# A change to a kernel

A Trainium2 kernel in raw Bass. Each change is traced through the code before it is run; then its result is given, and at the end why.

## The inputs

From the reference program:

~~~python
D_MODEL = 2048
BATCH = 1
SEQ = 256
DEPTH = 2
N_A_LAYERS = max(DEPTH // 2, 1)
N_B_LAYERS = DEPTH - N_A_LAYERS
SSM_EXPAND = 2
D_INNER = SSM_EXPAND * D_MODEL
SSM_HEAD_DIM = 64
SSM_HEADS = D_INNER // SSM_HEAD_DIM
SSM_GROUPS = 8
D_STATE = 128
D_CONV = 4
CHUNK = 128
GN = SSM_GROUPS * D_STATE
CONV_DIM = D_INNER + 2 * GN
D_IN_PROJ = D_INNER + CONV_DIM + SSM_HEADS
ATT_HEAD_DIM = 64
ATT_HEADS = D_MODEL // ATT_HEAD_DIM
KV_HEADS = 4
Q_PER_KV = ATT_HEADS // KV_HEADS
Q_WIDTH = ATT_HEADS * ATT_HEAD_DIM
KV_WIDTH = KV_HEADS * ATT_HEAD_DIM
WINDOW = 128
ROT_DIM = ATT_HEAD_DIM // 4
ROPE_THETA = 500000.0
ALPHA = (2.0 * DEPTH) ** 0.25
BETA = (8.0 * DEPTH) ** -0.25
EPS = 1e-5
DEPTH_2 = 1
N_MIXERS = 2
GRID_W = 64
NA_HEADS = 16
NA_HEAD_DIM = D_MODEL // NA_HEADS
WIN_H = 8
WIN_W = 16
ML_PROJ_FACTOR = 2
ML_INNER = ML_PROJ_FACTOR * D_MODEL
ML_HEADS = 4
ML_HEAD_DIM = ML_INNER // ML_HEADS
ML_QKV_BLOCK = 4
ML_CONV_K = 4
ML_CHUNK = 64
MLP_HIDDEN = 4 * D_MODEL
def setup_inputs(seed=0):
    out = dict(first_inputs(seed))
    for name, value in second_inputs(seed + 1).items():
        if name != "x":
            out[name + "_2"] = value
    return out
def setup_inputs(seed=0):
    import zlib
    import numpy as np
    out = dict(_drawn_inputs(seed))
    spreads = {}
    factors = {'a_conv_b': 5.252,
     'a_norm_w': 7.383,
     'kv_b': 8.0,
     'b_q_bias': 8.0,
     'b_sinks': 8.0,
     'norm_mix_2': 7.775,
     'norm_mlp_2': 9.415,
     'na_q_gain_2': 8.0,
     'na_k_gain_2': 8.0,
     'na_rel_bias_2': 2.903}
    for name, (base, spread) in spreads.items():
        noise = np.random.default_rng([zlib.crc32(name.encode()), seed]).standard_normal(out[name].shape)
        drawn = base * np.exp(spread * noise) if base else spread * noise
        out[name] = __import__('jax').numpy.asarray(drawn.astype(out[name].dtype))
    for name, factor in factors.items():
        out[name] = (out[name] * factor).astype(out[name].dtype)
    return out
~~~

## The kernel

This version passes the check below. Parts that the changes do not touch are left out, as marked.

~~~python
from contextlib import ExitStack
import numpy as np
import concourse.bass as bass
from concourse import mybir
F32 = mybir.dt.float32
F32R = mybir.dt.float32r
I32 = mybir.dt.int32
ALU = mybir.AluOpType
ACT = mybir.ActivationFunctionType
AX_X = mybir.AxisListType.X
P = 128
T = 256
TT = T // P
D = 2048
KT = D // P
PANEL = 512
LINE = 4 * PANEL
NB = PANEL // P
RING = 4
UPP = KT // 2
ENTRY_AHEAD = 3
NEG = -1e30
INNER = 2 * D
HD = 64
SSM_HEADS = INNER // HD
GROUPS = 8
HPG = SSM_HEADS // GROUPS
PAIRS = HPG // 2
CONV_DIM = INNER + 2 * GROUPS * P
CONV_TILES = CONV_DIM // P
XS_TILES = INNER // P
B_TILE0, C_TILE0 = XS_TILES, XS_TILES + GROUPS
BC_PANELS = 2 * GROUPS * P // PANEL
Z_BANKS = (0, 4)
SUM_AT, SPREAD_AT, NORMED_AT = 4, 7, 7
LAST_NORMED = 9
FIRST_Y_AT, Y_AT = (4, 5, 6, 7), (1, 3, 5, 7)
FIRST_WEIGHTED_AT = (0, 2, 4, 5, 7)
KCONV = 4
CONV_PANELS = CONV_DIM // PANEL
WIDE0, WIDE1 = BC_PANELS, CONV_PANELS - 1
LN_EPS = 1e-5
RMS_EPS = 1e-6
ALPHA = 4.0 ** 0.25
AH = D // HD
KVH = 4
QPK = AH // KVH
GATE_UNITS = D // PANEL * UPP
AP = AH // 2
PPK = AP // KVH
ASLOTS = 2 * GATE_UNITS + UPP
GATE_AT, WO_AT = GATE_UNITS, 2 * GATE_UNITS
KEYS_AT, PAIR0, STRIDE = UPP + 1, 12, 3
SCORES_AT = [PAIR0 + STRIDE * p for p in range(AP)]
QUERIES_AT = [KEYS_AT + 1] + [at - STRIDE for at in SCORES_AT[1:]]
TURNED_AT = [(at + 4, at + 5) for at in SCORES_AT]
VALUES_SLOT = [at + 6 for at in SCORES_AT]
GATED_AT = [max(VALUES_SLOT[2 * n + 1], GATE_AT + UPP * (n // 2 + 1)) + 1 for n in range(UPP)]
SPLIT_AT = [max(GATED_AT[n] + 1, WO_AT - UPP + n + 1) for n in range(UPP)]
X1_AT = GATE_AT
ROT = HD // 4
HALF = ROT // 2
ROPE_THETA = 500000.0
SWA_SCALE = HD ** -0.5
NH = 16
ND = D // NH
GW = 64
ROWS = T // GW
WW, WH = 16, 8
NA_SCALE = ND ** -0.5
BW = 2 * WW - 1
PADW = 2 * GW
DIAGS = 2 * ROWS - 1
KEPT_DIAGS = DIAGS - 1
HIDDEN = 4 * D
NV_UNITS = D // PANEL * UPP
NSLOTS = NV_UNITS + UPP
TURN_Q, TURN_K = 3, 5
NH_LATE = 3 * NH // 4
KEPT_AT = {NV_UNITS - 1: (0, 1), NV_UNITS: (2, 3), NV_UNITS + 1: (4, 5)}
VALUES_AT = [UPP * (h // 4 + 1) + 2 * (h % 4) + 1 if h < NH_LATE else NV_UNITS + 1 + h - NH_LATE for h in range(NH)]
QUARTERS = HIDDEN // D
X3_LATE = {UPP - 2: 2, UPP - 1: 3}
X3_AT = 0
DOWN_BANKS = (4, 6, 0, 2)
SQUARE_AT = 1
NORM_PIECES = 2 * D // PANEL
HEADS_KEPT, ROOTS = 4, 4
PHASES = [("xbc", CONV_DIM // PANEL, UPP), ("z", GROUPS, UPP), ("out", D // PANEL, 2 * UPP), ("kv", 1, UPP),
          ("q", D // PANEL, UPP), ("gate", D // PANEL, UPP), ("wo", D // PANEL, UPP), ("nq", D // PANEL, UPP),
          ("nk", D // PANEL, UPP), ("nv", D // PANEL, UPP), ("no", D // PANEL, UPP),
          ("mlp", QUARTERS * 8, UPP)]
UNIT0, u = {}, 0
for name, panels, per in PHASES:
    UNIT0[name] = u
    u += panels * per
UNITS = u
class Steps:
    def __init__(self, sem):
        self.sem, self.n, self.dyn = sem, 0, 0
    def done(self, ins):
        ins.then_inc(self.sem, 1)
        self.n += 1
        return self.n + self.dyn
    def wait(self, eng, value):
        eng.wait_ge(self.sem, value)
    def enter(self, i, per):
        self.saved = (self.n, self.dyn, per)
        self.dyn = self.dyn + i * per
    def leave(self, times):
        n, dyn, per = self.saved
        assert self.n - n == per, (self.n - n, per)
        self.n, self.dyn = n + per * times, dyn
SMALL = 14
def program(nc, xT, x, pos, conv_w, conv_b, dt_bias, a_log, d_skip, norm_w, w_in, w_out, kv_w, kv_b, b_in,
            q_bias, sinks, b_out, ln_g, ln_b, ln_gc, ln_bc, gains, q_gain, k_gain, rel_bias, w_qkv, w_o, w1, w2,
            out):
    es = ExitStack()
    with es:
        sems = {}
        def S(name):
            if name not in sems:
                sems[name] = es.enter_context(nc.semaphore(name))
            return sems[name]
        cursor = [16512]
        def place(name, shape, dt=F32, at=None):
            size = 4 * int(np.prod(shape[1:]))
            size = (size + 31) // 32 * 32
            if at is None:
                at = cursor[0]
                cursor[0] += size
            assert at + size <= 229344, (name, at, size)
            return nc.alloc_sbuf_tensor_at(name, list(shape), dt, offset=at)
        def align(to):
            cursor[0] = (cursor[0] + to - 1) // to * to
        ident = place("ident", [P, P])
        ones = place("ones", [P, 1])
        nhalf = place("nhalf", [P, TT * NH])
        g2col = place("g2col", [P, KT])
# ... lines 140 to 171 left out
        R = cursor[0]
# ... lines 173 to 252 left out
        ps = es.enter_context(nc.psum_tensor("ps", [P, 8, PANEL], F32))
        bias_dram = nc.dram_tensor("bias_scratch", [DIAGS * NH, GW, PADW], F32, kind="Internal").ap()
        cum_dram = nc.dram_tensor("cum_scratch", [SSM_HEADS, T], F32, kind="Internal").ap()
        def tile(t, n, k=1):
            if isinstance(n, int):
                v = t[:, n:n + k, :]
            else:
                v = t[:, bass.ds(n, k), :]
            return v.rearrange("p a b -> p (a b)")
        def cols(t, n, w):
            return t[:, n:n + w] if isinstance(n, int) else t[:, bass.ds(n, w)]
        def load_unit(sp, u, dyn, src):
            if u >= RING:
                sp.wait_ge(S("lo_ready"), u + 1 - RING + dyn * 8)
            sp.dma_start(raw[:, u % RING], src).then_inc(S(f"landed{u % RING}"), 16)
        def split_hi(act, u, dyn):
            act.wait_ge(S(f"landed{u % RING}"), 16 * (u // RING + 1) + dyn * (16 * 8 // RING))
            if u >= RING:
                act.wait_ge(S("unit_done"), u + 1 - RING + dyn * 8)
            act.activation(whi[:, u % RING], raw[:, u % RING], ACT.Copy).then_inc(S("hi_ready"), 1)
        def split_lo(dve, u, dyn):
            dve.wait_ge(S("hi_ready"), u + 1 + dyn * 8)
            dve.tensor_tensor(wlo[:, u % RING], raw[:, u % RING], whi[:, u % RING].bitcast(F32),
                              ALU.subtract).then_inc(S("lo_ready"), 1)
# ... lines 277 to 327 left out
        XBC, Z, OUT, KV, Q, GATE = (UNIT0[n] for n in ("xbc", "z", "out", "kv", "q", "gate"))
        WO, NQ, NK, NV, NO, MLP = (UNIT0[n] for n in ("wo", "nq", "nk", "nv", "no", "mlp"))
        END = UNITS
        L_KV, L_Q, L_GATE, L_WO, L_NQ, L_NK, L_NV, L_NO, L_MLP = 0, 1, 5, 9, 13, 17, 21, 25, 29
        ACC_BASE = (CONV_DIM // PANEL // 2 + 2, CONV_DIM // PANEL // 2 + 2)
        def rows2(w):
            return w.rearrange("(u t p) n -> u p t n", t=2, p=P)
        def wait(eng, name, value):
            if not isinstance(value, int) or value > 0:
                eng.wait_ge(S(name), value)
        block = es.enter_context(nc.Block())
# ... lines 339 to 352 left out
            def decay_rows(half):
                if half > 1:
                    sp.wait_ge(S("diff_ready"), 2 * (half - 1))
                src = cum_dram[half * HPG // 2:(half + 1) * HPG // 2, :].rearrange("h t -> (h t)")
                dst = cumb[:, half % 2].rearrange("p h t -> p (h t)")
                sp.dma_start(dst, src.rearrange("(a n) -> a n", a=1).to_broadcast([P, HPG // 2 * T]))\
                    .then_inc(S(f"cumb_in{half % 2}"), 16)
# ... lines 360 to 372 left out
            def stream(first, n, w, col0=0):
                v = rows2(w)
                with sp.Fori(0, n) as i:
                    for c in range(UPP):
                        load_unit(sp, first + c, i, v[c][:, :, bass.ds(i * PANEL + col0, PANEL)])
# ... lines 378 to 439 left out
            def group_sums(i):
                pool.wait_ge(S("sq_ready"), i + 1)
                pool.tensor_tensor(zs[:, 0:2, :].rearrange("p a b -> p (a b)"), zs[:, 0:2, :].rearrange("p a b -> p (a b)"),
                                   zs[:, 2:4, :].rearrange("p a b -> p (a b)"), ALU.add).then_inc(S("sq_half"), 1)
                pool.wait_ge(S("sq_half"), i + 1)
                pool.tensor_tensor(zs[:, 0, :], zs[:, 0, :], zs[:, 1, :], ALU.add).then_inc(S("sq_summed"), 1)
            def group_rstd(i):
                pool.wait_ge(S("ms_read"), i + 1)
                pool.tensor_tensor(rs2[:], ms2[:], nhalf[:, 0:TT], ALU.pow).then_inc(S("rs_ready"), 1)
# ... lines 449 to 454 left out
            def ln_rstd(n):
                for m in range(TT):
                    pool.wait_ge(S("mv_ready"), TT * n + m + 1)
                    v = g.done(pool.tensor_scalar_add(var[:, m:m + 1], mv[:, m, 1:2], LN_EPS))
                    g.wait(pool, v)
                    pool.tensor_tensor(rstd[:, m:m + 1], var[:, m:m + 1], nhalf[:, m:m + 1], ALU.pow)\
                        .then_inc(S("rstd_ready"), 1)
# ... lines 462 to 494 left out
            def neighbour_bias(half, n):
                src = bass.AP(bias_dram.tensor, (n + 1 - half) * NH * GW * PADW + GW - 1,
                              [[PADW - 1, GW], [GW * PADW, NH], [1, GW]])
                pool.dma_start(bias[half * GW:(half + 1) * GW, :, n * GW:(n + 1) * GW], src)\
                    .then_inc(S(f"bias_in{half}"), 16)
# ... lines 500 to 540 left out
        def _(act):
# ... lines 542 to 548 left out
            def load_small(some):
                for dst, src in some:
                    act.dma_start(dst, src).then_inc(S("small_in"), 16)
# ... lines 552 to 565 left out
            def silu(i, t):
                act.wait_ge(S("conv_done"), i + 1)
                v = tile(xbc, t, NB)
                act.activation(v, v, ACT.Silu).then_inc(S("silu_done"), 1)
            def silu_panel(i, t, at=RING - 1):
                for c in range(UPP):
                    split_hi(act, RING + UPP + c, i - 1)
                    if c == at:
                        silu(i - 1, t)
# ... lines 575 to 585 left out
            def low_half(n):
                act.wait_ge(S("unit_done"), UPP * (n + 1))
                act.wait_ge(S("conv_done"), n)
                b = 4 - n % 2 * 4
                act.activation(zs[:], ps[:, b:b + 4, T:2 * T], ACT.Copy).then_inc(S("xbc_low"), 1)
# ... lines 591 to 617 left out
            def group_squares(g):
                act.wait_ge(S("y2_ready"), g + 1)
                act.activation(zs[:].rearrange("p a b -> p (a b)"), tile(xbc, g * NB, NB), ACT.Square)\
                   .then_inc(S("sq_ready"), 1)
            def output_hi(g):
                act.wait_ge(S("y3_ready"), g + 1)
                act.activation(tile(yh, g * NB, NB), tile(xbc, g * NB, NB), ACT.Copy).then_inc(S("yh_ready"), 1)
            act.wait_ge(S("cumc_ready"), 1)
            decays(0)
            for g in range(GROUPS):
                for j in range(UPP):
# ... lines 629 to 631 left out
                    if j == 2 and g > 0:
                        group_squares(g - 1)
                    if j % 2 == 0 and PAIRS * g + j // 2 + 1 < PAIRS * GROUPS:
                        decays(PAIRS * g + j // 2 + 1)
                if g == 0:
                    silu(CONV_PANELS - 1, XS_TILES - NB)
# ... lines 638 to 656 left out
            def scaled(prod, kp, gain, shift):
                act.wait_ge(S("xt_mm"), UPP * (prod // 2) + kp + 1)
                wait(act, "x_ready", UPP * prod + kp - 1 if kp > 1 or prod else 0)
                for n in range(2):
                    k = 2 * kp + n
# ... lines 662 to 672 left out
            def splits(first, n, panel=None):
                with act.Fori(0, n) as i:
                    for c in range(UPP):
                        split_hi(act, first + RING + c, i)
                    if panel:
                        panel(i)
# ... lines 679 to 686 left out
            def gate_silu(n):
                act.wait_ge(S("unit_done"), GATE + (n + 1) * UPP)
                par = (L_GATE + n) % 2
                for e in range(2):
                    last = act.activation(tile(gT, n * NB + 2 * e, 2), ps[:, 2 * par + e, :], ACT.Silu)
                last.then_inc(S(f"acc_free{par}"), 1)
            def keys_by_feature(n):
                act.wait_ge(S("k_mm"), n + 1)
                act.activation(tile(kT, 2 * n, 2), ps[:, 4 + n, :], ACT.Copy).then_inc(S("k_turned"), 1)
            def queries_by_feature(p):
                act.wait_ge(S("q_mm"), p + 1)
                act.activation(qT[:, p % 2, :], ps[:, 6, 0:T], ACT.Copy).then_inc(S("q_turned"), 1)
# ... lines 699 to 705 left out
            def weights_by_key(p, e):
                act.wait_ge(S("pt_ready"), 2 * p + e + 1)
                wait(act, "o_done", p)
                act.activation(PTm[:, e], ps[:, 6, 0:3 * P], ACT.Copy).then_inc(S("pts_ready"), 1)
            def output_kept(p):
                act.wait_ge(S("o_done"), p + 1)
                act.activation(oT[:, p, :], ps[:, 7, (p % 2) * T:(p % 2 + 1) * T], ACT.Copy).then_inc(S("o_read"), 1)
            def gated_hi(n):
                act.wait_ge(S("gated"), n + 1)
                act.activation(xh[:, 2 * n:2 * n + 2, :], oT[:, 2 * n:2 * n + 2, :], ACT.Copy).then_inc(S("og_hi"), 1)
# ... lines 716 to 747 left out
            def rows(dst, n, u0, l0):
                act.wait_ge(S("unit_done"), u0 + (n + 1) * UPP)
                par = (l0 + n) % 2
                for m in range(TT):
                    last = act.activation(dst[:, m, n * PANEL:(n + 1) * PANEL], ps[:, 2 * par + m, :], ACT.Copy)
                last.then_inc(S(f"acc_free{par}"), 1)
# ... lines 754 to 764 left out
            def heads_turned(dst, gain, first):
                for n in range(NH // 2):
                    act.wait_ge(S("nt_mm"), first + n + 1)
                    act.activation(tile(dst, 2 * n, 2), ps[:, 4 + n % 4, :], ACT.Copy, scale=gain[:])\
                       .then_inc(S("nt_turned"), 1)
# ... lines 770 to 785 left out
            def n_weights(h):
                act.wait_ge(S("npt_mm"), h + 1)
                wait(act, "no_mm", h - 1)
                act.activation(nPT[:, h % 2].rearrange("p a b -> p (a b)"), ps[:, 6, :], ACT.Copy)\
                   .then_inc(S("npt_ready"), 1)
# ... lines 791 to 797 left out
            def kept_hi(n):
                act.wait_ge(S("no_read"), 2 * n + 2)
                act.activation(xh[:, 2 * n:2 * n + 2, :], oraw[n][:], ACT.Copy)\
                   .then_inc(S("no_hi"), 1)
# ... lines 802 to 817 left out
                for h, v in enumerate(VALUES_AT):
                    if j == v:
                        n_out(h)
                for h, v in enumerate(VALUES_AT):
                    if j == v - 3:
                        n_exp(h)
                if j >= NV_UNITS and j in KEPT_AT:
                    for n in KEPT_AT[j]:
                        kept_hi(n)
            splits(NO + UPP, 2)
            for c in range(UPP):
                split_hi(act, NO + 3 * UPP + RING + c, 0)
                if 0 < c < UPP - 1:
                    turned(c - 1)
            squares(1)
            turned(UPP - 2)
            turned(UPP - 1)
            def hidden_low(n, dyn):
                act.wait_ge(S("unit_done"), MLP + (n + 1) * UPP + dyn * (8 * UPP))
                b = 4 - n % 2 * 4
                act.activation(rl[:, n % 2], ps[:, b:b + 4, T:2 * T], ACT.Copy).then_inc(S("hidden_low"), 1)
            def hidden_hi(n, dyn):
                act.wait_ge(S("hidden_squared"), n + 1 + dyn * 4)
                act.activation(tile(ah, n * NB, NB), sq[:].rearrange("p a b -> p (a b)"), ACT.Copy)\
                   .then_inc(S("ah_ready"), 1)
            def quarter(q, lastq):
                for n in range(8):
                    for c in range(UPP - RING if lastq and n == 7 else UPP):
                        split_hi(act, MLP + n * UPP + RING + c, q * 8)
                        if c == SQUARE_AT and 0 < n <= 4:
                            hidden_hi(n - 1, q)
                    if n < 4:
                        hidden_low(n, q)
            with act.Fori(0, QUARTERS - 1) as q:
                quarter(q, False)
            quarter(QUARTERS - 1, True)
        @block.tensor
        def _(pe):
            def acc_free(par, k):
                pe.wait_ge(S(f"acc_free{par}"), k + 1)
            acc_free(0, 0)
            for c in range(UPP):
                pe.wait_ge(S("xl_ready"), c // 2 + 1)
                feature_unit(pe, XBC + c, 0, c, 0, xh, xl)
            pe.wait_ge(S("const_ready"), 1)
            pe.wait_ge(S("small_in"), 16 * SMALL)
            pe.matmul(ps[:, 7, 0:XS_TILES], e2[:], d2[:], start=True, stop=True).then_inc(S("dcol_mm"), 1)
            pe.wait_ge(S("wdl_ready"), 1)
            for n, a_ in enumerate((xh, xl)):
                for k in range(KT):
                    last = pe.matmul(ps[:, 4, 0:T], wdr[:, k, :], a_[:, k, :], start=(n == 0 and k == 0),
                                     stop=(n == 1 and k == KT - 1))
            last.then_inc(S("dt_mm"), 1)
            def conv_panel(n):
                acc_free(n % 2, n // 2)
                for c in range(UPP):
                    feature_unit(pe, XBC + UPP * n + c, 0, c, 2 * (n % 2), xh, xl)
            def wide_panel(n):
                if n == WIDE0:
                    pe.wait_ge(S("cumc_ready"), 1)
                elif n == WIDE0 + 1:
                    acc_free(1, n // 2 - 1 + 1)
                else:
                    pe.wait_ge(S("xbc_read"), n - WIDE0 - 1)
                for c in range(UPP):
                    wide_unit(pe, XBC + UPP * n + c, 0, c, 4 - n % 2 * 4)
            conv_panel(1)
            conv_panel(2)
            pe.wait_ge(S("ident_ready"), 1)
            pe.wait_ge(S("dlo_ready"), 1)
            for n, name in enumerate(("dt", "cum")):
                pe.wait_ge(S(name + "_ready"), 1)
                for c in range(2):
                    o = (2 * n + c) * SSM_HEADS
                    last = pe.transpose(ps[:, 5, o:o + SSM_HEADS], dv[name][:, c * P:(c + 1) * P],
                                        ident[0:SSM_HEADS, 0:SSM_HEADS])
            last.then_inc(S("dtt_mm"), 1)
            conv_panel(3)
            for n in range(WIDE0, WIDE1):
                wide_panel(n)
            pe.wait_ge(S("xbc_read"), WIDE1 - WIDE0 - 1)
            conv_panel(WIDE1)
            def states(g):
                pe.wait_ge(S("silu_done"), BC_PANELS)
                if g > 0:
                    pe.wait_ge(S("cb_read"), g)
                o, b, c = ps[:, 2 if g else 7, :], xbc[:, B_TILE0 + g, :], xbc[:, C_TILE0 + g, :]
                pe.matmul(o[:, 0:T], b[:, 0:P], c, start=True, stop=True, skip_group_check=True)
                pe.matmul(o[:, T:3 * P], b[:, P:T], c[:, P:T], start=False, stop=True,
                          skip_group_check=True).then_inc(S("cb_ready"), 1)
            def inputs_turned(g, c):
                pe.wait_ge(S("silu_done"), BC_PANELS + g + 1)
                if g + c > 0:
                    pe.wait_ge(S("xc_ready"), 2 * g + c)
                for n in range(NB):
                    last = pe.transpose(ps[:, 6, n * P:(n + 1) * P], xbc[:, g * NB + n, c * P:(c + 1) * P], ident[:])
                last.then_inc(S("xt_ready"), 1)
            def y_pair(p):
                g = p // PAIRS
                pe.wait_ge(S("m_ready"), p + 1)
                pe.wait_ge(S("xc_ready"), 2 * g + 2)
                if p > 0:
                    pe.wait_ge(S("y_read"), p)
                c0 = (p % 2) * T
                for lo, hi, k, first in ((0, T, 0, True), (P, T, 1, False)):
                    for e in range(2):
                        r, f = HD * e, (2 * (p % PAIRS) + e) * HD
                        m = Mm[:, p % 2, e, 0:T] if first else Mm[:, p % 2, e, T:3 * P]
                        last = pe.matmul(ps[r:r + HD, 3, c0 + lo:c0 + hi], xc[:, g % 2, k, f:f + HD], m, start=first,
                                         stop=not first, skip_group_check=True)
                last.then_inc(S("y_done"), 1)
            def square_sum(g):
                pe.wait_ge(S("sq_summed"), g + 1)
                pe.wait_ge(S("cb_read"), min(g + 3, GROUPS))
                for m in range(TT):
                    last = pe.matmul(ps[:, 2, 3 * P + m:3 * P + m + 1], zs[:, 0, m * P:(m + 1) * P], ones[:], start=True,
                                     stop=True, skip_group_check=True)
                last.then_inc(S("ms_done"), 1)
            def spread_rstd(g):
                pe.wait_ge(S("rs_ready"), g + 1)
                if g > 0:
                    pe.wait_ge(S("y3_ready"), g)
                for m in range(TT):
                    last = pe.matmul(ps[:, 7, m * P:(m + 1) * P], rs2[:, m:m + 1].to_broadcast([P, P]), ident[:],
                                     start=True, stop=True)
                last.then_inc(S("rb_ready"), 1)
            def group(g):
                y_at = Y_AT if g else FIRST_Y_AT
                for j in range(UPP):
                    if j == 0:
                        if g == 0:
                            acc_free(0, CONV_DIM // PANEL // 2)
                        elif g == 1:
                            pe.wait_ge(S("cumc_ready"), 1)
                        else:
                            pe.wait_ge(S("z_read"), g - 1)
                    feature_unit(pe, Z + g * UPP + j, 0, j, Z_BANKS[g % 2], xh, xl)
                    if g == 0 and j == 3:
                        acc_free(1, CONV_DIM // PANEL // 2)
                        inputs_turned(0, 1)
                    if j in y_at:
                        y_pair(PAIRS * g + y_at.index(j))
                    if g + 1 < GROUPS:
                        if j == 2:
                            states(g + 1)
                        if j == 4:
                            inputs_turned(g + 1, 0)
                        if j == 6:
                            inputs_turned(g + 1, 1)
                    if g > 0:
                        if j == SUM_AT:
                            square_sum(g - 1)
                        if j == SPREAD_AT:
                            spread_rstd(g - 1)
            acc_free(0, CONV_PANELS // 2)
            states(0)
            inputs_turned(0, 0)
            for g in range(GROUPS):
                group(g)
            def out_pair(i, first, last=False):
                for par in range(2):
                    acc_free(par, CONV_DIM // PANEL // 2 + i)
                    if first and par == 0:
                        pe.wait_ge(S("z_read"), GROUPS - 1)
                    if first and par == 1:
                        pe.wait_ge(S("y_read"), PAIRS * GROUPS)
                    for c in range(2 * UPP):
                        if first and par == 0 and c == SUM_AT + 1:
                            square_sum(GROUPS - 1)
                        if first and par == 0 and c == SPREAD_AT + 1:
                            spread_rstd(GROUPS - 1)
                        pe.wait_ge(S("yl_ready"), c // 2 + 1)
                        if last and par == 1 and c >= 2 * UPP - 2:
                            if c == 2 * UPP - 2:
                                token_tail(pe, OUT + D // PANEL * 2 * UPP - 2, c, 2 * par, yh, yl, XS_TILES)
                            continue
                        token_unit(pe, OUT + 2 * UPP * par + c, i * 4, c, 2 * par, yh, yl, XS_TILES)
            out_pair(0, True)
            out_pair(1, False, last=True)
            def turn(prod, src, first=0, end=UPP, late=False):
                for kp in range(first, end):
                    if not late:
                        wait(pe, "x_ready", UPP * prod + kp - 3)
                    bank = X3_LATE[kp] if late else 4 + kp % 4
                    for n in range(2):
                        for m in range(TT):
                            k = 2 * kp + n
                            last = pe.transpose(ps[:, bank, n * T + m * P:n * T + (m + 1) * P],
                                                src[:, m, k * P:(k + 1) * P], ident[:])
                    last.then_inc(S("xt_mm"), 1)
            def token_panels(first, l0, n, prod, tail=False):
                def panel(s_, i, tail=False):
                    par = (l0 + s_) % 2
                    acc_free(par, ACC_BASE[par] + (l0 + s_) // 2 + i)
                    for c in range(UPP):
                        pe.wait_ge(S("x_ready"), UPP * prod + c + 1)
                        if tail and c >= UPP - 2:
                            if c == UPP - 2:
                                pe.wait_ge(S("x_ready"), UPP * prod + UPP)
                                token_tail(pe, first + s_ * UPP + c, c, 2 * par, xh, xl, KT)
                            continue
                        token_unit(pe, first + s_ * UPP + c, i * 2, c, 2 * par, xh, xl, KT)
                if n == 1:
                    panel(0, 0)
                elif n == 2 and tail:
                    panel(0, 0)
                    panel(1, 0, tail=True)
                elif n == 2:
                    panel(0, 0)
                    panel(1, 0)
                else:
                    with pe.Fori(0, n // 2) as i:
                        panel(0, i)
                        panel(1, i)
            def identity_products(n):
                for _ in range(n):
                    pe.transpose(ps[:, 7, 0:P], ident[:], ident[:])
            def entry_panel(first, l0, prod, before):
                def turned(kp):
                    pe.wait_ge(S("xhat_ready"), before + kp // 2 + 1)
                    turn(prod, xtok, kp, kp + 1)
                par = l0 % 2
                acc_free(par, ACC_BASE[par] + l0 // 2)
                identity_products(10)
                pe.wait_ge(S("mv_ready"), prod + 2)
                identity_products(8)
                pe.wait_ge(S("rstd_ready"), prod + 2)
                identity_products(4)
                for kp in range(4):
                    turned(kp)
                for c in range(UPP):
                    pe.wait_ge(S("x_ready"), UPP * prod + c + 1)
                    token_unit(pe, first + c, 0, c, 2 * par, xh, xl, KT)
                    if c + 4 < UPP:
                        turned(c + 4)
            entry_panel(KV, L_KV, 0, 0)
            def keys_turned():
                pe.wait_ge(S("k_ready"), 1)
                for n in range(2):
                    for e in range(2):
                        for m in range(TT):
                            last = pe.transpose(ps[:, 4 + n, e * T + m * P:e * T + (m + 1) * P],
                                                kd[:, m, 2 * n + e].rearrange("p a b -> p (a b)"), ident[:])
                    last.then_inc(S("k_mm"), 1)
            def queries_turned(p):
                pe.wait_ge(S("rope_done"), p // PPK + 1)
                wait(pe, "pts_ready", 2 * sum(b < QUERIES_AT[p] for _, b in TURNED_AT))
                for m in range(TT):
                    last = pe.transpose(ps[:, 6, m * P:(m + 1) * P], qt[:, m, p * P:(p + 1) * P], ident[:])
                last.then_inc(S("q_mm"), 1)
# ... lines 1068 to 1140 left out
            def n_scores(h):
                wait(pe, "ns_read", h - 1)
                for m in range(TT):
                    last = pe.matmul(ps[:, 4 + h % 2, m * T:(m + 1) * T], nqT[:, h, m * P:(m + 1) * P], nkT[:, h, :],
                                     start=(m == 0), stop=True, skip_group_check=True)
                last.then_inc(S("ns_mm"), 1)
# ... lines 1147 to 1189 left out
            def x3_turned(kp):
                pe.wait_ge(S("x3_ready"), kp // 2 + 1)
                turn(4, xtok, kp, kp + 1, late=kp in X3_LATE)
# ... lines 1193 to 1209 left out
            def down_panel(n, q):
                pe.wait_ge(S("hidden_read"), q * 4 + 3 + n // 2 + 2)
                for c in range(UPP):
                    pe.wait_ge(S("a_ready"), q * 4 + (c // 2 + 1 + 2))
                    token_unit(pe, MLP + (4 + n) * UPP + c, q * 8, c, DOWN_BANKS[n], ah, al, KT)
# ... lines 1215 to 1220 left out
        def _(dve):
# ... lines 1222 to 1224 left out
            for c in range(4):
                dve.wait_ge(S("xh_ready"), c + 1)
                dve.tensor_tensor(xl[:, 4 * c:4 * c + 4, :], xin[:, 4 * c:4 * c + 4, :],
                                  xh[:, 4 * c:4 * c + 4, :].bitcast(F32), ALU.subtract).then_inc(S("xl_ready"), 1)
                split_lo(dve, c, 0)
            for c in range(RING):
                split_lo(dve, RING + c, 0)
            dve.wait_ge(S("wdh_ready"), 1)
            dve.tensor_tensor(wdr[:, :, SSM_HEADS:], wdt[:], wdr[:, :, 0:SSM_HEADS].bitcast(F32),
                              ALU.subtract).then_inc(S("wdl_ready"), 1)
            for c in range(RING, UPP):
                split_lo(dve, RING + c, 0)
            dve.wait_ge(S("dcol_mm"), 1)
            dve.tensor_copy(dcol[:], ps[:, 7, 0:XS_TILES])
            dve.wait_ge(S("xl_ready"), 4)
            one = d.done(dve.memset(dv["one"][:], 1.0))
            def conv(i, par, t0, wide=False):
                st = [None] * NB
                for k in range(KCONV):
                    for n in range(NB):
                        t = t0 + n
                        src = zs[:, n, :] if wide else ps[:, 2 * par + n // 2, (n % 2) * T:(n % 2 + 1) * T]
                        wk = cw[:, bass.ds(t, 1), KCONV - 1 - k:KCONV - k].rearrange("p a b -> p (a b)")
                        if k == 0:
                            ins = dve.tensor_scalar(tile(xbc, t), src, wk, cb[:, bass.ds(t, 1)], ALU.mult, ALU.add)
                        else:
                            d.wait(dve, st[n])
                            v = xbc[:, bass.ds(t, 1), k:T].rearrange("p a b -> p (a b)")
                            ins = dve.scalar_tensor_tensor(v, src[:, 0:T - k], wk, v, ALU.mult, ALU.add)
                        if k < KCONV - 1:
                            st[n] = d.done(ins)
                ins.then_inc(S("conv_done"), 1)
                dve.wait_ge(S("conv_done"), i + 1)
                dve.sem_inc(S(f"acc_free{par}"), 1)
            def wide_panel(n):
                dve.wait_ge(S("xbc_low"), n - WIDE0 + 1)
                b = 4 - n % 2 * 4
                s = d.done(dve.tensor_tensor(zs[:], ps[:, b:b + 4, 0:T], zs[:], ALU.add))
                d.wait(dve, s)
                dve.sem_inc(S("xbc_read"), 1)
                conv(n, n % 2, (n - WIDE0) * NB, wide=True)
                for c in range(UPP):
                    split_lo(dve, RING + UPP * (n + 1) + c, 0)
            def conv_panel(n, dyn, par, t0, more):
                dve.wait_ge(S("unit_done"), XBC + UPP * (n + 1) + dyn * UPP)
                conv(dyn + n, par, t0)
                if more:
                    for c in range(UPP):
                        split_lo(dve, RING + UPP * (n + 1) + c, dyn)
            conv_panel(0, 0, 0, B_TILE0, True)
            dve.wait_ge(S("dlo_ready"), 1)
            s = d.done(dve.scalar_tensor_tensor(dv["v"][:], ps[0:SSM_HEADS, 4, 0:T], dtb[:], dv["dlo"][:],
                                                ALU.add, ALU.add))
            d.wait(dve, s)
            dve.scalar_tensor_tensor(dv["nab"][:], dv["v"][:], -1.0, dv["v"][:], ALU.mult, ALU.min)\
               .then_inc(S("nab_ready"), 1)
            dve.wait_ge(S("ln_ready"), 1)
            dve.scalar_tensor_tensor(dv["dt"][:], dv["v"][:], 0.0, dv["nab"][:], ALU.max, ALU.add)\
               .then_inc(S("dt_ready"), 1)
            dve.wait_ge(S("dt_ready"), 1)
            s = d.done(dve.tensor_scalar(dv["da"][:], dv["dt"][:], aexp[:], -1.0, ALU.mult, ALU.mult))
            d.wait(dve, s)
            dve.tensor_tensor_scan(dv["cum"][:], dv["one"][:], dv["da"][:], 0.0, ALU.mult, ALU.add)\
               .then_inc(S("cum_ready"), 1)
            for c in range(UPP):
                if c == UPP // 2:
                    conv_panel(1, 0, 1, B_TILE0 + NB, False)
                split_lo(dve, RING + UPP * 2 + c, 0)
            conv_panel(2, 0, 0, B_TILE0 + 2 * NB, False)
            dve.wait_ge(S("dtt_mm"), 1)
            dve.tensor_copy(dtt[:].rearrange("p a b -> p (a b)"), ps[:, 5, 0:2 * SSM_HEADS])
            dve.tensor_copy(cumc[:].rearrange("p a b -> p (a b)"), ps[:, 5, 2 * SSM_HEADS:4 * SSM_HEADS])\
               .then_inc(S("cumc_ready"), 1)
            for c in range(UPP):
                split_lo(dve, RING + UPP * 3 + c, 0)
            dve.wait_ge(S("cumc_ready"), 1)
            conv_panel(3, 0, 1, B_TILE0 + 3 * NB, True)
            for n in range(WIDE0, WIDE1):
                wide_panel(n)
            conv_panel(WIDE1, 0, 1, XS_TILES - NB, False)
            def states_masked(g):
                dve.wait_ge(S("cb_ready"), g + 1)
                if g > 1:
                    dve.wait_ge(S("m_ready"), PAIRS * (g - 1))
                dve.tensor_tensor(CBs[:, g % 2], ps[:, 2 if g else 7, 0:3 * P], mask01[:], ALU.mult).then_inc(S("cb_read"), 1)
            def inputs_scaled(g, c):
                dve.wait_ge(S("xt_ready"), 2 * g + c + 1)
                if g > 1:
                    dve.wait_ge(S("y_done"), PAIRS * (g - 1))
                src = ps[:, 6, :].rearrange("p (h d) -> p h d", d=HD)
                scale = dtt[:, c, g * HPG:(g + 1) * HPG].unsqueeze(2).to_broadcast([P, HPG, HD])
                dve.tensor_tensor(xc[:, g % 2, c].rearrange("p (h d) -> p h d", d=HD), src, scale, ALU.mult)\
                   .then_inc(S("xc_ready"), 1)
            def weighted(p):
                dve.wait_ge(S("exp_done"), p + 1)
                dve.wait_ge(S("cb_read"), p // PAIRS + 1)
                if p > 1:
                    dve.wait_ge(S("y_done"), p - 1)
                cb_ = CBs[:, p // PAIRS % 2].unsqueeze(1).to_broadcast([P, 2, 3 * P])
                dve.tensor_tensor(Mm[:, p % 2], Dm[:, p % 2], cb_, ALU.mult).then_inc(S("m_ready"), 1)
            def y_read(p):
                dve.wait_ge(S("y_done"), p + 1)
                v = xbc[:, p, :]
                dve.scalar_tensor_tensor(v, v, dcol[:, p:p + 1], ps[:, 3, (p % 2) * T:(p % 2 + 1) * T],
                                         ALU.mult, ALU.add).then_inc(S("y_read"), 1)
            def gated_rows(g):
                dve.wait_ge(S("z_read"), g + 1)
                dve.wait_ge(S("y_read"), PAIRS * (g + 1))
                v = tile(xbc, g * NB, NB)
                dve.tensor_tensor(v, v, zs[:].rearrange("p a b -> p (a b)"), ALU.mult).then_inc(S("y2_ready"), 1)
            def mean_square(g):
                dve.wait_ge(S("ms_done"), g + 1)
                if g > 0:
                    dve.wait_ge(S("rs_ready"), g)
                dve.tensor_scalar(ms2[:], ps[:, 2, 3 * P:3 * P + TT], 1.0 / PANEL, LN_EPS, ALU.mult, ALU.add)\
                   .then_inc(S("ms_read"), 1)
            def normed(g):
                dve.wait_ge(S("rb_ready"), g + 1)
                dve.wait_ge(S("sq_ready"), g + 1)
                for n in range(NB):
                    v = tile(xbc, g * NB + n)
                    last = dve.scalar_tensor_tensor(v, v, cols(nw, g * NB + n, 1), ps[:, 7, 0:T], ALU.mult, ALU.mult)
                last.then_inc(S("y3_ready"), 1)
            def output_lo(g):
                dve.wait_ge(S("yh_ready"), g + 1)
                dve.tensor_tensor(tile(yl, g * NB, NB), tile(xbc, g * NB, NB), tile(yh, g * NB, NB).bitcast(F32),
                                  ALU.subtract).then_inc(S("yl_ready"), 1)
            dve.wait_ge(S("const_ready"), 1)
            states_masked(0)
            inputs_scaled(0, 0)
            for g in range(GROUPS):
                for j in range(UPP):
                    split_lo(dve, Z + g * UPP + RING + j, 0)
                    if g == 0 and j == 1:
                        inputs_scaled(0, 1)
                    if g == 0 and 4 <= j < UPP - 1:
                        y_read(j - 4)
                    if g == 0 and j in FIRST_WEIGHTED_AT:
                        weighted(FIRST_WEIGHTED_AT.index(j))
                    if g > 0 and j % 2 == 0:
                        y_read(PAIRS * g + j // 2 - 1)
                    if j == 1 and g > 0:
                        gated_rows(g - 1)
                    if j == 2 and g > 1:
                        output_lo(g - 2)
                    if g + 1 < GROUPS:
                        if j in (5, 7):
                            inputs_scaled(g + 1, j // 2 - 2)
                        if j == 3:
                            states_masked(g + 1)
                    if j == SUM_AT + 1 and g > 0:
                        mean_square(g - 1)
                    if g > 0 and j % 2 == 1 and PAIRS * g + j // 2 + 1 < PAIRS * GROUPS:
                        weighted(PAIRS * g + j // 2 + 1)
                    if j == NORMED_AT and g > 0:
                        normed(g - 1)
            def residual(i, m, par):
                v = xtok[:, m, bass.ds(i * PANEL, PANEL)]
                s = d.done(dve.scalar_tensor_tensor(v, v, ALPHA, ps[:, 2 * par + m, :], ALU.mult, ALU.add))
                d.wait(dve, s)
                if m == TT - 1:
                    dve.sem_inc(S(f"acc_free{par}"), 1)
                return d.done(dve.bn_stats(stats[:, m, bass.ds(i, 1), :].rearrange("p a b -> p (a b)"), v))
            def norm_stats(m):
                d.wait(dve, d.n)
                dve.bn_aggr(mv[:, m, :], stats[:, m].rearrange("p a b -> p (a b)")).then_inc(S("mv_ready"), 1)
            def angles():
                pf = ang[0][:, 0, :, 0]
                dve.wait_ge(S("small_in"), 16 * SMALL)
                s = d.done(dve.tensor_copy(pf, posi[:]))
                d.wait(dve, s)
                th, kk, rr, r1, r2 = ang[1][:, 0], ang[1][:, 1], ang[2][:, 0], ang[2][:, 1], ang[3][:, 1]
                for n in range(HALF):
                    f = float(np.float32(ROPE_THETA) ** np.float32(-2.0 * n / ROT))
                    s = d.done(dve.tensor_scalar(th[:, :, n], pf, f, None, ALU.mult))
                d.wait(dve, s)
                s = d.done(dve.tensor_scalar(kk, th, 1.0 / (2 * np.pi), 1.5 * 2 ** 23, ALU.mult, ALU.add))
                d.wait(dve, s)
                s = d.done(dve.tensor_scalar(kk, kk, 1.5 * 2 ** 23, None, ALU.subtract))
                d.wait(dve, s)
                c1 = 6.28125
                c2 = float(np.float32(np.round((2 * np.pi - c1) * 2 ** 21) / 2 ** 21))
                c3 = 2 * np.pi - c1 - c2
                for src, c_, dst in ((th, c1, rr), (rr, c2, r1), (r1, c3, r2)):
                    s = d.done(dve.scalar_tensor_tensor(dst, kk, -c_, src, ALU.mult, ALU.add))
                    d.wait(dve, s)
                dve.scalar_tensor_tensor(ang[4][:, 1], r2, -1.0, r2, ALU.mult, ALU.max).then_inc(S("ang_ready"), 1)
            def out_panel(i, par, first, last=False):
                for c in range(2 * UPP - 2 if last else 2 * UPP):
                    split_lo(dve, OUT + RING + 2 * UPP * par + c, i * 4)
                    if (i, par, c) == (0, 1, 2):
                        angles()
                    if first and c == 0:
                        y_read(PAIRS * GROUPS - 1)
                    if first and c == 1:
                        gated_rows(GROUPS - 1)
                    if first and c == 2:
                        output_lo(GROUPS - 2)
                    if first and c == SUM_AT + 2:
                        mean_square(GROUPS - 1)
                    if first and c == LAST_NORMED:
                        normed(GROUPS - 1)
                    if first and c == LAST_NORMED + 2:
                        output_lo(GROUPS - 1)
                if first:
                    dve.wait_ge(S("xtok_in"), 32)
                if last:
                    return
                dve.wait_ge(S("unit_done"), OUT + 2 * UPP * (par + 1) + i * 4 * UPP)
                for m in range(TT):
                    residual(i * 2 + par, m, par)
            def last_rows(n, end, par):
                for m in range(TT):
                    if m == 0:
                        dve.wait_ge(S("first_rows_done"), n + 1)
                    else:
                        dve.wait_ge(S("unit_done"), end)
                    residual(D // PANEL - 1, m, par)
                    norm_stats(m)
            out_panel(0, 0, True)
            out_panel(0, 1, False)
            out_panel(1, 0, False)
            out_panel(1, 1, False, last=True)
            last_rows(0, KV, 1)
            def xhat(n, m, at):
                if at == 0:
                    dve.wait_ge(S("rstd_ready"), TT * n + m + 1)
                v = xtok[:, m, at * PANEL:(at + 1) * PANEL]
                last = dve.tensor_scalar(v, v, mv[:, m, 0:1], rstd[:, m:m + 1], ALU.subtract, ALU.mult)
                if m == TT - 1:
                    last.then_inc(S("xhat_ready"), 1)
            def scaled(prod, kp, first):
                dve.wait_ge(S("xtmp_ready"), first + kp + 1)
                hi, lo = xh[:, 2 * kp:2 * kp + 2, :], xl[:, 2 * kp:2 * kp + 2, :]
                s = d.done(dve.tensor_copy(hi, xtmp[:, kp % 2]))
                d.wait(dve, s)
                dve.tensor_tensor(lo, xtmp[:, kp % 2], hi.bitcast(F32), ALU.subtract).then_inc(S("x_ready"), 1)
            def entry_panel(n, first, prod, rows=None):
                for m, at in ((0, 0), (0, 1), (1, 0), (1, 1), (0, 2), (1, 2)):
                    xhat(n, m, at)
                scaled(prod, 0, UPP * n)
                xhat(n, 0, 3)
                xhat(n, 1, 3)
                for kp in range(1, ENTRY_AHEAD):
                    scaled(prod, kp, UPP * n)
                for c in (2, 1):
                    split_lo(dve, first - c + RING, 0)
                for c in range(UPP):
                    if c + ENTRY_AHEAD < UPP:
                        scaled(prod, c + ENTRY_AHEAD, UPP * n)
                    split_lo(dve, first + RING + c, 0)
                    if rows and c == UPP - ENTRY_AHEAD:
                        rows()
            entry_panel(0, KV, 0)
            def turned(kp):
                dve.wait_ge(S("xh_turned"), kp + 1)
                bank = X3_LATE[kp] if kp in X3_LATE else 4 + kp % 4
                for n in range(2):
                    k = 2 * kp + n
                    last = dve.scalar_tensor_tensor(xl[:, k, :], ps[:, bank, n * T:(n + 1) * T],
                                                    rcol[:, 1, k:k + 1], xh[:, k, :].bitcast(F32),
                                                    ALU.mult, ALU.subtract)
                last.then_inc(S("x_ready"), 1)
            dve.wait_ge(S("unit_done"), KV + UPP)
            dve.wait_ge(S("kvb_in"), 16)
            for m in range(TT):
                s = d.done(dve.tensor_tensor(kvt[:, m, :], ps[:, m, :], kvbias[:], ALU.add))
            d.wait(dve, s)
            dve.sem_inc(S("acc_free0"), 1)
            dve.wait_ge(S("cs_ready"), 1)
            def rotate(t, heads):
                v = t.rearrange("p m (h d) -> p m h d", d=HD)
                x1, x2 = v[:, :, :, 0:HALF], v[:, :, :, HALF:ROT]
                cos, sin = (cs[:, n].unsqueeze(2).to_broadcast([P, TT, heads, HALF]) for n in range(2))
                a, b, c, e = (rope[n][:, :, 0:heads, :] for n in range(4))
                dve.tensor_tensor(a, x1, cos, ALU.mult)
                dve.tensor_tensor(b, x2, sin, ALU.mult)
                dve.tensor_tensor(c, x2, cos, ALU.mult)
                s = d.done(dve.tensor_tensor(e, x1, sin, ALU.mult))
                d.wait(dve, s)
                dve.tensor_tensor(x1, a, b, ALU.subtract)
                return d.done(dve.tensor_tensor(x2, c, e, ALU.add))
            s = rotate(kvt[:, :, 0:KVH * HD], KVH)
            d.wait(dve, s)
            for m in range(TT):
                src = kvt[:, m, 0:KVH * HD].rearrange("p (h d) -> p h d", d=HD).unsqueeze(2)\
                    .to_broadcast([P, KVH, 2, HD])
                last = dve.tensor_copy(kd[:, m], src)
            last.then_inc(S("k_ready"), 1)
            dve.wait_ge(S("mask_ready"), 3)
            s = d.done(dve.tensor_scalar(nsnk[:], snk[:], -1.0, None, ALU.mult))
            d.wait(dve, s)
            def norm_row(i, sem, out):
                at, m, b = i // (2 * TT), i // 2 % TT, i % 2
                v, w = xtok[:, m, at * PANEL:(at + 1) * PANEL], lnrow[:, b, at * PANEL:(at + 1) * PANEL]
# ... lines 1520 to 1565 left out
            def gated(n):
                dve.wait_ge(S("o_read"), 2 * n + 2)
                par = (L_GATE + n // 2) % 2
                dve.wait_ge(S(f"acc_free{par}"), 1 + ACC_BASE[par] + (L_GATE + n // 2) // 2 + 1)
                dve.tensor_tensor(tile(oT, 2 * n, 2), tile(oT, 2 * n, 2), tile(gT, 2 * n, 2), ALU.mult)\
                   .then_inc(S("gated"), 1)
            def gated_lo(n):
                dve.wait_ge(S("og_hi"), n + 1)
                dve.tensor_tensor(xl[:, 2 * n:2 * n + 2, :], oT[:, 2 * n:2 * n + 2, :],
                                  xh[:, 2 * n:2 * n + 2, :].bitcast(F32), ALU.subtract).then_inc(S("x_ready"), 1)
# ... lines 1576 to 1681 left out
            def kept_lo(n):
                dve.wait_ge(S("no_hi"), n + 1)
                dve.tensor_tensor(xl[:, 2 * n:2 * n + 2, :], oraw[n][:], xh[:, 2 * n:2 * n + 2, :].bitcast(F32),
                                  ALU.subtract).then_inc(S("x_ready"), 1)
# ... lines 1686 to 1706 left out
            def add_panel(i, m, par):
                v = xtok[:, m, bass.ds(i * PANEL, PANEL)] if not isinstance(i, int) else \
                    xtok[:, m, i * PANEL:(i + 1) * PANEL]
                return dve.tensor_tensor(v, v, ps[:, 2 * par + m, :], ALU.add)
# ... lines 1711 to 1739 left out
            def hidden_lo(n, dyn):
                dve.wait_ge(S("ah_ready"), n + 1 + dyn * 4)
                dve.tensor_tensor(tile(al, n * NB, NB), sq[:].rearrange("p a b -> p (a b)"),
                                  tile(ah, n * NB, NB).bitcast(F32), ALU.subtract).then_inc(S("a_ready"), 1)
# ... lines 1744 to 1768 left out
def kernel(**inputs):
# ... lines 1770 to 1773 left out
    def by_feature(v):
        return copy(v.reshape(-1, KT, P).transpose(2, 0, 1))
# ... lines 1776 to 1788 left out
    aps = {name: nc.dram_tensor(name, v.shape, mybir.dt.from_np(v.dtype), kind="ExternalInput").ap()
           for name, v in arrays.items()}
    out = nc.dram_tensor("out", (T, D), F32, kind="ExternalOutput").ap()
# ... lines 1792 to 1796 left out
~~~

## The check

Each version is built for the chip and then run in the instruction-level simulator with its race detector on. The run must end, and the outputs must be finite and agree with the reference within bounds. A version can fail by a data race, a semaphore race, a deadlock, NaN or inf, wrong values, a read of memory that it has not written, or a refusal by the build. The simulator fills memory that was never written with NaN and refuses most reads of bytes that still belong to an earlier tile.

## Change 1, to the kernel above

~~~diff
--- before.py
+++ after.py
@@ -34,8 +34,8 @@
 Z_BANKS = (0, 4)
 SUM_AT, SPREAD_AT, NORMED_AT = 4, 7, 7
 LAST_NORMED = 9
-FIRST_Y_AT, Y_AT = (4, 5, 6, 7), (1, 3, 5, 7)
-FIRST_WEIGHTED_AT = (0, 2, 4, 5, 7)
+FIRST_Y_AT, Y_AT = (5, 7), (3, 7)
+WEIGHTED_AT, FIRST_WEIGHTED_AT = (1, 2, 5, 6), (0, 2, 6, 7)
 KCONV = 4
 CONV_PANELS = CONV_DIM // PANEL
 WIDE0, WIDE1 = BC_PANELS, CONV_PANELS - 1
@@ -916,8 +916,8 @@
                 g = p // PAIRS
                 pe.wait_ge(S("m_ready"), p + 1)
                 pe.wait_ge(S("xc_ready"), 2 * g + 2)
-                if p > 0:
-                    pe.wait_ge(S("y_read"), p)
+                if p > 1:
+                    pe.wait_ge(S("y_read"), p - p % 2)
                 c0 = (p % 2) * T
                 for lo, hi, k, first in ((0, T, 0, True), (P, T, 1, False)):
                     for e in range(2):
@@ -956,7 +956,8 @@
                         acc_free(1, CONV_DIM // PANEL // 2)
                         inputs_turned(0, 1)
                     if j in y_at:
-                        y_pair(PAIRS * g + y_at.index(j))
+                        for e in range(2):
+                            y_pair(PAIRS * g + 2 * y_at.index(j) + e)
                     if g + 1 < GROUPS:
                         if j == 2:
                             states(g + 1)
@@ -1354,15 +1355,20 @@
             inputs_scaled(0, 0)
             for g in range(GROUPS):
                 for j in range(UPP):
+                    y_at, m_at = (Y_AT, WEIGHTED_AT) if g else (FIRST_Y_AT, FIRST_WEIGHTED_AT)
+                    if j - 1 == y_at[0]:
+                        y_read(PAIRS * g)
+                        y_read(PAIRS * g + 1)
+                    if j == 0 and g > 0:
+                        y_read(PAIRS * g - 2)
+                        y_read(PAIRS * g - 1)
+                    if j in m_at and (g > 0 or j > 0):
+                        weighted(PAIRS * g + m_at.index(j))
                     split_lo(dve, Z + g * UPP + RING + j, 0)
                     if g == 0 and j == 1:
                         inputs_scaled(0, 1)
-                    if g == 0 and 4 <= j < UPP - 1:
-                        y_read(j - 4)
-                    if g == 0 and j in FIRST_WEIGHTED_AT:
-                        weighted(FIRST_WEIGHTED_AT.index(j))
-                    if g > 0 and j % 2 == 0:
-                        y_read(PAIRS * g + j // 2 - 1)
+                    if g == 0 and j == 0:
+                        weighted(0)
                     if j == 1 and g > 0:
                         gated_rows(g - 1)
                     if j == 2 and g > 1:
@@ -1374,8 +1380,6 @@
                             states_masked(g + 1)
                     if j == SUM_AT + 1 and g > 0:
                         mean_square(g - 1)
-                    if g > 0 and j % 2 == 1 and PAIRS * g + j // 2 + 1 < PAIRS * GROUPS:
-                        weighted(PAIRS * g + j // 2 + 1)
                     if j == NORMED_AT and g > 0:
                         normed(g - 1)
             def residual(i, m, par):
@@ -1415,6 +1419,7 @@
                     if (i, par, c) == (0, 1, 2):
                         angles()
                     if first and c == 0:
+                        y_read(PAIRS * GROUPS - 2)
                         y_read(PAIRS * GROUPS - 1)
                     if first and c == 1:
                         gated_rows(GROUPS - 1)
~~~

### Trace

1. The diff, hunk by hunk.
 - Constants: `FIRST_Y_AT` becomes (5, 7) and `Y_AT` (3, 7). `WEIGHTED_AT` = (1, 2, 5, 6) is new, and `FIRST_WEIGHTED_AT` becomes (0, 2, 6, 7).
 - `y_pair`: its wait on `y_read` goes from p for p > 0 to p - p%2 for p > 1. It writes bank 3 and reads Mm and xc.
 - `group`: each y slot issues two `y_pair` calls.
 - DVE group loop: `y_read` calls come in twos at y_at[0]+1 and at j == 0 of the next group. `weighted` moves ahead of `split_lo`, and the old `weighted` line goes.
 - `out_panel`: `y_read(30)` joins `y_read(31)` at c == 0.

2. Counts. PAIRS = 4, GROUPS = 8, so p runs 0..31.
 - Group 0 on PE: j=5 issues p=0,1 and j=7 issues p=2,3. Group g on PE: j=3 issues 4g, 4g+1 and j=7 issues 4g+2, 4g+3.
 - DVE reads: group 0 reads 0,1 at j=6. Group g reads 4g-2, 4g-1 at j=0 and 4g, 4g+1 at j=4. `out_panel` reads 30, 31.
 - Every p is read once and in order. `weighted` gives 0..3 in group 0 (p=0 after the split, since `g > 0 or j > 0` bars the early call) and 4g..4g+3 later, 32 in all. The counts close.

3. Does the deferred `weighted` deadlock? In group 0, `weighted(2)` at j=6 waits `y_done` >= 1. `y_pair(0)` at PE j=5 needs `m_ready` 1 and `xc_ready` 2, both made by DVE j<=1. `y_pair(1)` needs `m_ready` 2, from DVE j=2. At j=7, `y_pair(2)` waits `y_read` >= 2, made at DVE j=6, and `y_pair(3)` needs `m_ready` 4, made at DVE j=7 ahead of its split. PE unit 7 needs only the split of DVE j=3. No cycle here.

4. Middle group g=3.
 - PE j=3: `y_pair(12)` waits `m_ready` 13 (DVE j=1), `xc_ready` 8 (group 2, j=7) and `y_read` 12 (DVE j=0). `y_pair(13)` waits `m_ready` 14 (DVE j=2).
 - DVE j=4: `y_read(12)` and `y_read(13)` wait `y_done` 13 and 14, which need nothing later from DVE.
 - DVE j=5: `weighted(14)` waits `y_done` 13, already met.
 - PE j=7: `y_pair(14)` needs `y_read` 14 (DVE j=4), and `y_pair(15)` needs `m_ready` 16 (DVE j=6).
 - ACT calls `decays(4g+3)` at j=4, before `weighted(4g+3)` at DVE j=6. The body of `decays` is left out, so its own waits are not judged.
 On the printed lines no loop closes.

5. Buffer reuse. Mm[:, p%2] is rewritten by `weighted(p)` after `y_done` >= p-1, that is after `y_pair(p-2)`. CBs[(g+1)%2] is rewritten after `m_ready` >= 4g, which covers all `weighted` of group g-1. xc[:, (g+1)%2] is rewritten after `y_done` >= 4g. All three waits still cover the moved calls.

6. Bytes in bank 3. `y_pair(p)` writes columns (p%2)*256 up to +256. Odd p=13 overwrites the half that `y_read(11)` read, and `y_pair(12)`, ahead of it in the queue, waited for 12 reads. Even p=14 waits `y_read` >= 14, beyond the read of p=12. Byte-level reuse is therefore ordered. For p=0 and 1 without a wait, `acc_free(1, CONV_DIM // PANEL // 2)` at j=3 has already ordered the convolution's reads of banks 2 and 3.

7. Written bits. `y_pair(13)` has start=True on rows 0:64 and 64:128, clearing the bits of bank 3 in all quadrants. `y_pair(12)` has already issued its last accumulating matmul, and PE matmuls complete in program order. Data of the even half stays, as the Trainium skill's PSUM page says that only bits are cleared. Values are unharmed.

8. Can DVE read bank 3 while PE writes it? The read of the even half is guarded by `dve.wait_ge(S("y_done"), p + 1)`. For p=0 that passes on `y_done` 1, the increment on the last matmul of `y_pair(0)`. `y_pair(1)` follows at once on PE, waiting only for `m_ready` 2 and `xc_ready` 2. It writes `ps[r:r + HD, 3, 256:512]` on all partitions while `y_read(0)` reads `ps[:, 3, 0:256]` on all partitions. Bank and quadrants are shared; only columns differ.

9. Does some other wait order them? DVE reaches `y_read(0)` at j=6 after the split of j=5. Through `hi_ready` and `unit_done` that split proves feature unit j=5 done, taking `unit_done` as one count per unit. The `y_pair` calls come after `feature_unit` in slot 5, so unit 5 proves nothing about `y_pair(1)`. `weighted(1)`, which frees `y_pair(1)`, sits earlier on DVE than `y_read(0)`. In the other direction, `y_pair(1)` has no `y_read` wait, as `p > 1` is false. Neither order is enforced.

10. The same for later pairs. `y_pair(13)` waits `y_read` >= 12, which does not include the read of p=12, and `y_read(12)` waits `y_done` >= 13, which does not include `y_pair(13)`. The j=0 reads, p=10 against `y_pair(11)`, and the last pair, p=30 against `y_pair(31)`, have the same hole. Before the change `y_pair(p)` waited `y_read` >= p, which kept bank 3 to one engine at a time although the halves alternated. The Trainium skill's PSUM page says that a TensorE write and a VectorE read in one bank and quadrant collide even at disjoint columns, and that the guard must be by bank and quadrant.

11. Other places. `gated_rows(g-1)` at j=1 needs `y_read` 4g, given at j=0 on its own queue. `out_pair` with par 1 writes banks 2 and 3 after `y_read` >= 32, and so stays ordered. Bank 2 stays guarded by `cb_read` and the `ms_read`/`rs_ready` chain. The omitted bodies of `feature_unit`, `decays` and `token_unit` do not add a wait between the two consecutive `y_pair` calls, which are printed in full.

12. Forecast: values and counts hold and no deadlock is visible. The fault is the unordered pair in bank 3, met first at `y_read(0)` against `y_pair(1)` and repeated for every even p. Missing order is certain; actual overlap in time depends on how late DVE arrives. A PSUM bank conflict is the expected first failure.

Verdict before the run: it fails with a data race (chance of passing: 12 in 100).

### Result

The version failed with a data race.

~~~text
PsumBankConflict: PSUM bank conflict (core 0): DVE READ(ps) and the earlier PE WRITE(ps) both use PSUM bank 3, partitions 0-31, and nothing orders them: the earlier instruction is PE instruction #2060 and engine DVE is only synchronized with PE instructions through #2057.
Prior Instruction I-6654 :  PE Matmult out=[dt.float32@ps_set+1920:[[4096, 64], [1, 128]]] in=[dt.float32@Mm_95_set+1024:[[1536, 128], [1, 128]], dt.float32@xc_81_set+640:[[2048, 128], [1, 64]]] start_tensor_calc=False stop_tensor_calc=True tile_size=(128, 64) tile_position=(0, 0) 
Current Instruction I-18539 : DVE TensorScalarPtr wait:S[y_done]>=1 out=[dt.float32@xbc_84_set:[[12288, 128], [1, 256]]] in=[dt.float32@xbc_84_set:[[12288, 128], [1, 256]], dt.float32@dcol_104_set:[[32, 128], [1, 1]], dt.float32@ps_set+1536:[[4096, 128], [1, 256]]] op0=AluOpType.mult reverse0=False op1=AluOpType.add reverse1=False apply_transpose=False is_tensor_scalar_addr=False is_scalar_tensor_tensor=True is_tensor_tensor_scan=False negate_second_output=False  update:S[y_read]++1
~~~

## Trying a fix

Steps 8 to 10 already found this. PE instruction #2060 is an odd-half matmul (output at ps+1920, bank 3), which the DVE wait `y_done>=1` leaves open. `y_read` must wait for both products of its pair; restoring the `y_pair` wait would undo the pairing.

~~~diff
--- before.py
+++ after.py
@@ -1325,5 +1325,5 @@
                 dve.tensor_tensor(Mm[:, p % 2], Dm[:, p % 2], cb_, ALU.mult).then_inc(S("m_ready"), 1)
             def y_read(p):
-                dve.wait_ge(S("y_done"), p + 1)
+                dve.wait_ge(S("y_done"), p - p % 2 + 2)
                 v = xbc[:, p, :]
                 dve.scalar_tensor_tensor(v, v, dcol[:, p:p + 1], ps[:, 3, (p % 2) * T:(p % 2 + 1) * T],
~~~

Reads p and p+1 of an even p start after `y_done` reaches p+2, and `y_pair(p + 2)` waits for both reads, so bank 3 alternates between PE and DVE. The longer wait needs `weighted(p + 1)` earlier on DVE: j=2 precedes the reads at j=6 or j=4, and j=7 or j=6 precedes those at the next j=0. No printed cycle closes; the left-out waits around `decays` remain the main risk. Chance of passing: 86 in 100.

The patched version passed the check.

The passing run bears out the cause and the forecast that no cycle closes around the left-out waits. The patched version was not run on a chip. The patch cures the fault: for odd p the wait keeps its old value, and only the count that even reads wait for rises. Those that nothing else ordered give up the overlap with the pair's odd product, which bank 3 does not allow; the pairing stays. The printed lines show no other place to mend.

## Why change 1 failed

The rule that decides the case is on the Trainium skill's PSUM page: a TensorE write and a VectorE read must be ordered by bank and quadrant, not by column. In the original kernel the wait of `y_pair(p)` on `y_read` >= p kept bank 3 to one engine at a time. A chip would be harmed whenever the accesses overlap: that page reports PSUM_COLLISION and wrong data read, even at disjoint columns.

The trace in hindsight. Steps 8 and 9 decided it: the run stopped at their exact pair.

Step 10 is false for the last pair, p=30 against `y_pair(31)`, and for p=10 against `y_pair(11)`, and so is step 12's "for every even p". `y_read(30)` follows `split_lo` of unit OUT+4. `split_hi` for that unit waits `unit_done` >= OUT+1, and unit OUT is issued on PE after `y_pair(31)`. This takes one `unit_done` per unit, as step 9 did; `token_unit` is left out.

For p=10, DVE has already passed `normed(1)` at j=7 of group 2, which waits `rb_ready` >= 2, and PE issues that `spread_rstd(1)` in slot 7 after `y_pair(11)`. The same chain orders every j=0 read from group 2 on, and `y_read(30)` as well, through `normed(6)`. Group 0 has no `spread_rstd`, so p=2 stays open. On the printed lines the open pairs are p=2 and p=0, 4, ..., 28, 9 of 16. The failing run stopped at p=0, so it did not test the later ones.

Steps 3 and 4 found no deadlock; the patched version, with stricter waits, agrees. The bodies of `decays` and `feature_unit` stayed unseen.

To carry over. When a change batches writers of alternating halves of one PSUM bank and relaxes the wait between them, check that each read by another engine is ordered, by its own wait or through other waits, before or after every write of the batch in its quadrants, because the order is needed per bank and quadrant rather than per column.
